# A change to a kernel

A Trainium2 kernel in raw Bass. Each change is traced through the code before it is run; then its result is given, and at the end why.

## The inputs

From the reference program:

~~~python
D_MODEL = 1024
BATCH = 1
SEQ = 1024
DEPTH = 2
DEC_BATCH = 8
DEC_SEQ = 8
PAST_LEN = 8192
PAGE_SIZE = 128
N_AB_LAYERS = (DEPTH + 1) // 2
N_CD_LAYERS = DEPTH // 2
D_A = D_MODEL // 2
CONV_A = 3
N_HEADS_B = 8
NOPE_DIM = 64
ROPE_DIM = 32
V_DIM = 64
Q_RANK = 384
KV_RANK = 256
ROPE_THETA = 10000.0
Q_BLOCK = 128
D_C = D_MODEL // 2
CONV_C = 31
D_D = D_MODEL // 2
G_D = 8
CHUNK = 128
D_FF = ((8 * D_MODEL // 3 + 255) // 256) * 256
D_IN_AB = 3 * D_A + Q_RANK + KV_RANK + ROPE_DIM
D_MIX_AB = D_A + N_HEADS_B * V_DIM
D_IN_CD = 2 * D_C + 2 * D_D
D_MIX_CD = D_C + D_D
EPS = 1e-6
NEG_INF = -1e30
SCALE_B = (NOPE_DIM + ROPE_DIM) ** -0.5
kernel_name = 'hybrid_shortconv_mla_conformer_gmlp_step'
~~~

The reference program's inputs, by name, type and shape:

~~~text
x_prompt: float32 [1, 1024, 1024]
x_sample: float32 [8, 8, 1024]
cache_ckv: float32 [1, 640, 128, 256]
cache_kpe: float32 [1, 640, 128, 32]
state_conv_a: float32 [1, 8, 2, 512]
state_conv_c: float32 [1, 8, 30, 512]
page_table: int32 [8, 64]
c_prompt: float32 [1, 1024]
c_sample: float32 [8, 1024]
w_mod: float32 [2, 1024, 6144]
b_mod: float32 [2, 6144]
norm_mix_pre: float32 [2, 1024]
norm_mix_post: float32 [2, 1024]
norm_ffn_pre: float32 [2, 1024]
norm_ffn_post: float32 [2, 1024]
w_in_ab: float32 [1, 1024, 2208]
conv_a_w: float32 [1, 3, 512]
q_norm: float32 [1, 384]
w_q_up: float32 [1, 384, 768]
kv_norm: float32 [1, 256]
w_kv_up: float32 [1, 256, 1024]
w_out_ab: float32 [1, 1024, 1024]
w_in_cd: float32 [1, 1024, 2048]
conv_c_w: float32 [1, 31, 512]
conv_c_b: float32 [1, 512]
ln_c_g: float32 [1, 512]
ln_c_b: float32 [1, 512]
ln_v_g: float32 [1, 512]
ln_v_b: float32 [1, 512]
w_spatial: float32 [1, 8, 128, 128]
b_spatial: float32 [1, 8, 128]
w_out_cd: float32 [1, 1024, 1024]
w_ffn_gate: float32 [2, 1024, 2816]
w_ffn_up: float32 [2, 1024, 2816]
w_ffn_down: float32 [2, 2816, 1024]
~~~

## The kernel

This version passes the check below. Parts that the changes do not touch are left out, as marked.

~~~python
from contextlib import ExitStack
from types import SimpleNamespace
import numpy as np
import concourse.bass as bass
from concourse import mybir
ALU = mybir.AluOpType
ACT = mybir.ActivationFunctionType
AX = mybir.AxisListType
F32 = mybir.dt.float32
F32R = mybir.dt.float32r
I32 = mybir.dt.int32
ds = bass.ds
P = 128
D = 1024
KD = D // P
# ... lines 16 to 18 left out
T = NPR + NSA
# ... lines 20 to 29 left out
FF = 2816
FG = 256
NFG = FF // FG
# ... lines 33 to 35 left out
SCALE = float(QH) ** -0.5
# ... lines 37 to 44 left out
M_SHM, M_SCM, M_GM, M_SHF, M_SCF, M_GF = 0, 8, 16, 24, 32, 40
# ... lines 46 to 53 left out
def apart(eng, passed):
    eng.sem_inc(passed, 1)
# ... lines 56 to 63 left out
def sems(nc, cm, *names):
    made = [nc.alloc_semaphore(f"{n}_{nc.next_id()}") for n in names]
    cm.owned += made
    return made
def tile(nc, cm, name, shape, dt=F32):
    return cm.enter_context(nc.sbuf_tensor(f"{name}_{nc.next_id()}", shape, dt))
def samples(ap):
    return ap[:, NPR:T].rearrange("p (b t) -> p b t", b=NB)
def stage_setup(c):
    nc = c.nc
    with Stage(nc) as cm:
# ... lines 75 to 79 left out
        loaded, ones_set, sig, act_in, turned, copied = sems(
            nc, cm, "loaded", "ones_set", "sig", "silu_c", "turned", "copied")
        block = cm.enter_context(nc.Block())
        par = [(0, 0, c.b_mod.rearrange("l (r p) -> (l r) p", p=P))]
        for r0, src in ((R_MIXPRE, c.norm_mix_pre), (R_MIXPOST, c.norm_mix_post),
                        (R_FFNPRE, c.norm_ffn_pre), (R_FFNPOST, c.norm_ffn_post),
                        (R_QN, c.q_norm), (R_KVN, c.kv_norm), (R_CB, c.conv_c_b),
                        (R_LG, c.ln_c_g), (R_LB, c.ln_c_b)):
# ... lines 88 to 92 left out
        def _(sp):
            sp.dma_start(c.cst[:, :], c.consts).then_inc(loaded, 16)
            for t, r0, src in par:
                sp.dma_start(nat[r0:r0 + src.shape[0], t, :], src).then_inc(loaded, 16)
            sp.dma_start(cn[0:1, :], c.c_prompt).then_inc(loaded, 16)
            sp.dma_start(cn[1:9, :], c.c_sample).then_inc(loaded, 16)
            sp.dma_start(san[:, :], c.state_conv_a.rearrange("l b k d -> (l b k) d")).then_inc(loaded, 16)
            sp.dma_start(scn[:, :, :], c.state_conv_c.rearrange("l (h b) k d -> (l b k) h d", h=2)
                         ).then_inc(loaded, 16)
            sp.dma_start(c.pages[:, :], c.page_table.rearrange("(o b) n -> o (b n)", o=1)).then_inc(loaded, 16)
        @block.gpsimd
        def _(pool):
            pool.memset(c.ones[:, :], 1.0).then_inc(ones_set, 1)
        @block.scalar
        def _(act):
            act.wait_ge(loaded, 16 * (n_loads))
            act.activation(csg[:, :], cn[:, :], ACT.Sigmoid).then_inc(sig, 1)
# ... lines 110 to 138 left out
def stage_modulation(c):
    nc = c.nc
    W = 512
    NPAN = 6 * D // W
    B = 3
    NGR = 2 * NPAN // B
    with Stage(nc) as cm:
        raw = [tile(nc, cm, f"w_mod{u}", [P, KD, W]) for u in range(B)]
# ... lines 147 to 150 left out
        c_hi, c_lo, hi_done, lo_done, made, copied, folded, taken, scaled, passed, pe_passed = sems(
            nc, cm, "c_hi", "c_lo", "hi_done", "lo_done", "made", "copied", "folded", "taken", "scaled", "passed",
            "pe_passed")
        block = cm.enter_context(nc.Block())
        @block.sync
        def _(sp):
            for l in range(2):
                with sp.Fori(0, NPAN // B) as i:
                    for u in range(B):
                        sp.wait_ge(lo_done, NPAN * l + B * i + u + 1)
                        apart(sp, passed)
                        sp.dma_start(raw[u][:, :, :], w_cols(c.w_mod[l], i * B * W + u * W, W)).then_inc(mod_in[u], 16)
# ... lines 163 to 174 left out
        def _(act):
            act.activation(c18[:, :, 0:9], c.cT[:, :, :], ACT.Copy).then_inc(c_hi, 1)
            def hi(i, u):
                act.wait_ge(mod_in[u], 16 * i + 16)
                act.wait_ge(made, B * i + u + 1)
                act.activation(wm[u][:, 0, :, :], raw[u][:, :, :], ACT.Copy).then_inc(hi_done, 1)
            def out(i, u):
                act.wait_ge(made, B * i + u + 4)
                act.wait_ge(folded, B * i + u + 1)
                act.activation(mt[u][:, :], c.ps[0:18, u, :], ACT.Copy).then_inc(copied, 1)
            pipeline(act, hi, 2, out)
        @block.tensor
        def _(pe):
            pe.sem_inc(made, 3)
            pe.sem_inc(folded, 3)
            pe.wait_ge(c_lo, 1)
            def products(i, u):
                pe.wait_ge(lo_done, B * i + u + 4)
# ... lines 193 to 198 left out
                ins.then_inc(made, 1)
# ... lines 200 to 209 left out
        def _(dve):
            dve.sem_inc(lo_done, 3)
            dve.sem_inc(taken, 3)
            dve.sem_inc(copied, 3)
            dve.wait_ge(c_hi, 1)
            dve.tensor_tensor(c18[:, :, 9:18], c.cT[:, :, :], c18[:, :, 0:9].bitcast(F32), ALU.subtract).then_inc(c_lo, 1)
            def lo(i, u):
                dve.wait_ge(hi_done, B * i + u + 1)
                dve.tensor_tensor(wm[u][:, 1, :, :], raw[u][:, :, :], wm[u][:, 0, :, :].bitcast(F32),
                                  ALU.subtract).then_inc(lo_done, 1)
            def bias(i, u):
# ... lines 221 to 223 left out
                dve.tensor_tensor(c.mod[:, ds(n0, 4), :], c.ps[:, B + u, 0:36].rearrange("p (n v) -> p n v", v=9),
                                  b, ALU.add).then_inc(taken, 1)
# ... lines 226 to 236 left out
def stage_load_x(c, X):
    nc = c.nc
    with Stage(nc) as cm:
        xin = [tile(nc, cm, f"x_nat{u}", [P, D]) for u in range(2)]
        xin_s = tile(nc, cm, "x_nat_s", [NSA, D])
        x_in = sems(nc, cm, "x_in0", "x_in1")
        xs_in, turned, copied = sems(nc, cm, "xs_in", "turned", "copied")
        ps = [c.ps[:, 2 * u:2 * u + 2, :].rearrange("p a (b n) -> p (a b) n", n=P) for u in range(3)]
        block = cm.enter_context(nc.Block())
        @block.sync
        def _(sp):
            sp.dma_start(xin_s[:, :], c.x_sample.rearrange("b t d -> (b t) d")).then_inc(xs_in, 16)
            with sp.Fori(0, NPR // P // 2) as i:
                for u in range(2):
                    sp.wait_ge(turned, 2 * i + u + 1)
                    sp.dma_start(xin[u][:, :], c.x_prompt[0, ds(i * 2 * P + u * P, P), :]).then_inc(x_in[u], 16)
        @block.tensor
        def _(pe):
            pe.sem_inc(turned, 2)
            with pe.Fori(0, NPR // P // 2) as i:
                for u in range(2):
                    pe.wait_ge(x_in[u], 16 * i + 16)
# ... lines 259 to 267 left out
        def _(dve):
            dve.sem_inc(copied, 2)
            with dve.Fori(0, NPR // P // 2) as i:
                for u in range(2):
                    dve.wait_ge(turned, 2 * i + u + 3)
                    dve.tensor_copy(X[:, :, ds(i * 2 * P + u * P, P)], ps[u]).then_inc(copied, 1)
            dve.wait_ge(turned, 3 + NPR // P)
            dve.tensor_copy(X[:, :, NPR:T], ps[2][:, :, 0:NSA])
def stage_store_x(c, X):
    nc = c.nc
    with Stage(nc) as cm:
        xo = [tile(nc, cm, f"y_nat{u}", [P, D]) for u in range(2)]
        y_out = sems(nc, cm, "y_out0", "y_out1")
        turned, copied = sems(nc, cm, "turned", "copied")
        block = cm.enter_context(nc.Block())
        NTL = NPR // P + 1
        @block.tensor
        def _(pe):
            for t in range(NTL):
                n = P if t < NTL - 1 else NSA
                if t >= 2:
                    pe.wait_ge(copied, t - 1)
                for k in range(KD):
                    ins = pe.transpose(c.ps[0:n, 2 * (t % 2) + k // 4, (k % 4) * P:(k % 4 + 1) * P],
                                       X[:, k, t * P:t * P + n], c.ident)
                ins.then_inc(turned, 1)
        @block.vector
        def _(dve):
            for t in range(NTL):
                n = P if t < NTL - 1 else NSA
                dve.wait_ge(turned, t + 1)
                if t >= 2:
                    dve.wait_ge(y_out[t % 2], 16 * (t // 2))
                dve.tensor_copy(xo[t % 2][0:n, :].rearrange("p (a n) -> p a n", a=2),
                                c.ps[0:n, 2 * (t % 2):2 * (t % 2) + 2, :]).then_inc(copied, 1)
        @block.sync
        def _(sp):
            for t in range(NTL):
                sp.wait_ge(copied, t + 1)
                dst = c.y_prompt[0, t * P:(t + 1) * P, :] if t < NTL - 1 else c.y_sample.rearrange("b t d -> (b t) d")
                n = P if t < NTL - 1 else NSA
                sp.dma_start(dst, xo[t % 2][0:n, :]).then_inc(y_out[t % 2], 16)
            sp.wait_ge(y_out[0], 16 * ((NTL + 1) // 2))
            sp.wait_ge(y_out[1], 16 * (NTL // 2))
def sum_quarters(pe, c, bank, sq, start, stop):
    for q in range(4):
        ins = pe.matmul(c.ps[32 * q:32 * q + 32, bank, 0:Q], c.ones[:, 0:32], sq[:, q * Q:(q + 1) * Q],
                        start=start, stop=stop, skip_group_check=True)
    return ins
def spread_quarters(pe, c, bank, packed):
    for q in range(4):
# ... lines 319 to 328 stand in the diff
        hs = tile(nc, cm, "h_samples", [P, KD, NSA])
        rs = [tile(nc, cm, f"row_scale{j}", [P, T]) for j in range(2)]
        packed = tile(nc, cm, "packed_scale", [P, Q])
        (x_in, x_out, squared, paired, summed, inverse, rooted, spread, scale_set, res_s, gated, added_dve, added_pool, pre_s, scaled,
# ... lines 333 to 345 stand in the diff
            else:
                eng.wait_ge(added_dve, k + 1 - sum(p < k for p in BY_POOL))
        def lo_set(eng, k):
            if k in BY_POOL:
                eng.wait_ge(lo_pool, BY_POOL.index(k) + 1)
            else:
                eng.wait_ge(lo_dve, k + 1 - sum(p < k for p in BY_POOL))
        @block.sync
# ... lines 354 to 359 stand in the diff
                    sp.wait_ge(added_pool, len(BY_POOL))
                sp.dma_start(spill, X[:, :, :]).then_inc(x_out, 16)
                sp.wait_ge(x_out, 16)
# ... lines 363 to 372 stand in the diff
                        added(act, k)
                    act.activation(sq[k % 4][:, :], src(k), ACT.Square, scale=D ** -0.5).then_inc(squared, 1)
                act.wait_ge(inverse, 2 * j + 2)
                act.activation(packed[:, :], packed[:, :], ACT.Sqrt).then_inc(rooted, 1)
                act.wait_ge(spread, j + 1)
                act.activation(quads(rs[j][:, :]), c.ps[:, 4 * j:4 * j + 4, 0:Q], ACT.Copy).then_inc(scale_set, 1)
            if pre:
                mb = NM * pre[0] + pre[2]
                for k in range(KD):
                    act.wait_ge(scaled, k + 1)
                    b = c.mod[:, mb + k, 0:1]
                    if k in BY_POOL:
                        act.activation(h[k % 3][:, :], h[k % 3][:, :], ACT.Identity, bias=b).then_inc(shifted, 1)
                        act.wait_ge(shifted, BY_POOL.index(k) + 1)
                        act.activation(HS[:, 0, k, 0:NPR], h[k % 3][:, :], ACT.Copy).then_inc(hi_done, 1)
                    else:
                        act.activation(HS[:, 0, k, 0:NPR], h[k % 3][:, :], ACT.Identity, bias=b).then_inc(hi_done, 1)
                act.wait_ge(pre_s, 3)
                act.activation(HS[:, 0, :, NPR:T], hs[:, :, :], ACT.Copy).then_inc(hi_done, 1)
        @block.tensor
        def _(pe):
            for j, (src, n) in enumerate(phases):
# ... lines 395 to 403 stand in the diff
        def _(dve):
            def row_scales(j):
# ... lines 406 to 412 stand in the diff
                dve.wait_ge(inverse, 2 * j + 1)
                dve.reciprocal(packed[:, :], packed[:, :]).then_inc(inverse, 1)
                dve.wait_ge(scale_set, j + 1)
            def of_samples(part, l):
                m = NM * l + part
                return c.mod[:, m:m + KD, 1:9].unsqueeze(3).broadcast_to([P, KD, NB, NT])
            def by_seq(ap):
                return ap.rearrange("p k (b t) -> p k b t", b=NB)
            if res:
                l, part = res
                m0 = NM * l + part
                row_scales(0)
# ... lines 425 to 430 stand in the diff
                    if k == 0:
# ... lines 432 to 440 stand in the diff
                j = len(phases) - 1
                row_scales(j)
                r = rs[j]
                step = Link(dve, pre_s)
                def low(k):
                    if k not in BY_POOL:
                        dve.wait_ge(hi_done, k + 1)
                        dve.scalar_tensor_tensor(out=HS[:, 1, k, 0:NPR], in0=h[k % 3][:, :], scalar=c.mod[:, mb + k, 0:1],
                                                 in1=HS[:, 0, k, 0:NPR].bitcast(F32), op0=ALU.add, op1=ALU.subtract
                                                 ).then_inc(lo_dve, 1)
                for k in range(KD):
                    if k >= 3:
                        lo_set(dve, k - 3)
                    dve.scalar_tensor_tensor(out=h[k % 3][:, :], in0=X[:, k, 0:NPR], scalar=c.mod[:, ma + k, 0:1],
# ... lines 455 to 457 left out
                    if k == 0:
                        step(dve.tensor_tensor(hs[:, :, :], X[:, :, NPR:T],
                                               r[:, NPR:T].unsqueeze(1).broadcast_to([P, KD, NSA]), ALU.mult))
                    elif k == 1:
                        step(dve.tensor_tensor(by_seq(hs[:, :, :]), by_seq(hs[:, :, :]), of_samples(p_scale, l), ALU.mult))
                    elif k == 2:
                        step(dve.tensor_tensor(by_seq(hs[:, :, :]), by_seq(hs[:, :, :]), of_samples(p_shift, l), ALU.add))
                low(KD - 1)
                dve.wait_ge(hi_done, KD + 1)
                dve.tensor_tensor(HS[:, 1, :, NPR:T], hs[:, :, :], HS[:, 0, :, NPR:T].bitcast(F32), ALU.subtract
                                  ).then_inc(lo_dve, 1)
        @block.gpsimd
        def _(pool):
            if res:
                if load is not None:
                    pool.wait_ge(x_in, 16)
                pool.wait_ge(res_s, 2)
                for k in BY_POOL:
                    pool.wait_ge(gated, k + 1)
                    pool.tensor_tensor(X[:, k, :], X[:, k, :], Y[:, k, :], ALU.add).then_inc(added_pool, 1)
            if pre:
                for k in BY_POOL:
                    pool.wait_ge(hi_done, k + 1)
                    pool.tensor_tensor(HS[:, 1, k, 0:NPR], h[k % 3][:, :], HS[:, 0, k, 0:NPR].bitcast(F32),
                                       ALU.subtract).then_inc(lo_pool, 1)
class Stream:
    def __init__(self, c, cm, K, KM=P):
        nc = c.nc
        self.c, self.K = c, K
        self.raw = [tile(nc, cm, f"w_raw{u}", [P, K, KM]) for u in range(2)]
        self.w = [tile(nc, cm, f"w_split{u}", [P, 2, K, KM], F32R) for u in range(2)]
        self.loaded = sems(nc, cm, "w_loaded0", "w_loaded1")
        self.hi_done = sems(nc, cm, "w_hi0", "w_hi1")
        self.lo_done = sems(nc, cm, "w_lo0", "w_lo1")
        self.computed, self.emptied, self.passed = sems(nc, cm, "computed", "emptied", "passed")
    def set(self, u):
        return self.c.ps[:, 4 * u:4 * u + 4, 0:Q]
    def load(self, sp, u, turn, src, m=P):
        sp.wait_ge(self.lo_done[u], turn + 1)
        apart(sp, self.passed)
        sp.dma_start(self.raw[u][:, :, 0:m], src).then_inc(self.loaded[u], 16)
    def hi(self, act, u, turn, n, m=P):
        act.wait_ge(self.loaded[u], 16 * turn + 16)
        act.wait_ge(self.computed, n + 1)
        act.activation(self.w[u][:, 0, :, 0:m], self.raw[u][:, :, 0:m], ACT.Copy).then_inc(self.hi_done[u], 1)
    def lo(self, pool, u, turn, m=P):
        pool.wait_ge(self.hi_done[u], turn + 1)
        pool.tensor_tensor(self.w[u][:, 1, :, 0:m], self.raw[u][:, :, 0:m], self.w[u][:, 0, :, 0:m].bitcast(F32),
                           ALU.subtract).then_inc(self.lo_done[u], 1)
    def start(self, pe=None, act=None, pool=None):
        if pe is not None:
            pe.sem_inc(self.computed, 2)
        if act is not None:
            act.sem_inc(self.emptied, 2)
        if pool is not None:
            pool.sem_inc(self.lo_done[0], 1)
            pool.sem_inc(self.lo_done[1], 1)
    def products(self, pe, u, turn, n, HS, m=P):
# ... lines 516 to 523 stand in the diff
                                start=(k == 0 and j == 0), stop=(k == K - 1 and j == 2))
    return ins
def w_cols(w, start, m=P):
# ... lines 527 to 537 stand in the diff
        def _(sp):
            with sp.Fori(0, NI) as i:
                for u in range(2):
                    S.load(sp, u, i, w_cols(w, i * 2 * P + u * P))
            sp.dma_start(X[:, :, :], spill).then_inc(x_in, 16)
            sp.wait_ge(x_in, 16)
        @block.gpsimd
        def _(pool):
            S.start(pool=pool)
            with pool.Fori(0, NI) as i:
                for u in range(2):
                    S.lo(pool, u, i)
        @block.tensor
        def _(pe):
            S.start(pe=pe)
            with pe.Fori(0, NI) as i:
                for u in range(2):
                    S.products(pe, u, i, 2 * i + u, HS)
        @block.scalar
        def _(act):
            S.start(act=act)
            S.hi(act, 0, 0, 0)
# ... lines 560 to 580 stand in the diff
        wd = tile(nc, cm, "wd_split", [P, 2, NF, D], F32R)
        split = [wg, wu, wd]
        sg = tile(nc, cm, "sg", [P, T])
        gu = tile(nc, cm, "gu", [P, T])
        hid = tile(nc, cm, "hid", [P, 2, NF, T], F32R)
        loaded = sems(nc, cm, "wg_in", "wu_in", "wd_in")
        hi_done = sems(nc, cm, "wg_hi", "wu_hi", "wd_hi")
# ... lines 588 to 593 stand in the diff
        def fills_before(i):
            return FIRST + PER * (i - 1)
        PLACE0 = {"g0": 0, "u0": 1, "g1": 2, "u1": 3}
        PLACE = {"g0": 0, "d": 1, "u0": 9, "g1": 10, "u1": 11}
        def at(i, what):
            if isinstance(i, int) and i == 0:
                return PLACE0[what]
# ... lines 601 to 618 stand in the diff
            if j == 0:
                eng.wait_ge(computed, at(i - 1, "g1") + 1)
            elif j == 1:
                eng.wait_ge(computed, at(i - 1, "u1") + 1)
            else:
                eng.wait_ge(computed, at(i, "d") + 8)
        def to_hi(act, j, i):
            act.wait_ge(loaded[j], 16 * i + 16)
            w_free(act, j, i)
            act.activation(split[j][:, 0, :, :], raw[j][:, :, :], ACT.Copy).then_inc(hi_done[j], 1)
        def to_lo(pool, j, i):
            pool.wait_ge(hi_done[j], i + 1)
            pool.tensor_tensor(split[j][:, 1, :, :], raw[j][:, :, :], split[j][:, 0, :, :].bitcast(F32),
                               ALU.subtract).then_inc(lo_done[j], 1)
        @block.gpsimd
# ... lines 634 to 640 stand in the diff
                to_lo(pool, 0, i)
                to_lo(pool, 1, i)
                to_lo(pool, 2, i)
        @block.scalar
        def _(act):
            def sigmoid(i, f):
                n = at(i, f"g{f}")
                act.wait_ge(computed, n + 1)
                act.wait_ge(gated, 2 * i + f + 1)
                act.activation(quads(sg[:, :]), sets[0], ACT.Sigmoid).then_inc(sig_done, 1)
# ... lines 651 to 658 stand in the diff
            to_hi(act, 0, 1)
            hidden_hi(0, 1)
            to_hi(act, 1, 1)
            def step(i, last):
                sigmoid(i, 0)
                to_hi(act, 2, i)
                hidden_hi(i, 0)
                sigmoid(i, 1)
                if not last:
                    to_hi(act, 0, i + 1)
                hidden_hi(i, 1)
                if not last:
                    to_hi(act, 1, i + 1)
            with act.Fori(1, NFG - 1) as i:
                step(i, False)
            step(NFG - 1, True)
        @block.tensor
        def _(pe):
            def free_set(n):
                if isinstance(n, int) and n < 2:
                    return
                pe.wait_ge(emptied, n - 1)
            def gate(i, f):
                n = at(i, f"g{f}")
                free_set(n)
                pe.wait_ge(lo_done[0], i + 2)
                three_pass(pe, c.ps, 0, wg, HS, KD, f * P, P).then_inc(computed, 1)
            def up(i, f):
                n = at(i, f"u{f}")
                free_set(n)
                pe.wait_ge(lo_done[1], i + 2)
                three_pass(pe, c.ps, 4, wu, HS, KD, f * P, P).then_inc(computed, 1)
            def down(i, n0, b0):
                pe.wait_ge(hid_lo, 2 * i + 2)
                pe.wait_ge(lo_done[2], i + 2)
# ... lines 694 to 700 stand in the diff
            with pe.Fori(1, NFG) as i:
                gate(i, 0)
                down(i - 1, at(i, "d"), 1)
                up(i, 0)
                gate(i, 1)
                up(i, 1)
# ... lines 707 to 712 stand in the diff
            def gate(i, f):
                dve.wait_ge(sig_done, 2 * i + f + 1)
                dve.tensor_tensor(quads(sg[:, :]), quads(sg[:, :]), sets[0], ALU.mult).then_inc(emptied, 1)
            def up(i, f):
                n = at(i, f"u{f}")
                dve.wait_ge(computed, n + 1)
                dve.wait_ge(emptied, at(i, f"g{f}") + 1)
                dve.tensor_tensor(quads(gu[:, :]), quads(sg[:, :]), sets[1], ALU.mult).then_inc(gated, 1)
            def lower(i, f):
                dve.wait_ge(hid_hi, 2 * i + f + 1)
                dve.sem_inc(emptied, 1)
                dve.tensor_tensor(hid[:, 1, f, :], gu[:, :], hid[:, 0, f, :].bitcast(F32), ALU.subtract).then_inc(hid_lo, 1)
            def down(n0, b0):
                for d in range(KD):
                    dve.wait_ge(computed, n0 + d + 1)
                    dve.tensor_tensor(quads(Y[:, d, :]), quads(Y[:, d, :]), sets[(b0 + d) % 2], ALU.add).then_inc(emptied, 1)
# ... lines 729 to 731 left out
            gate(0, 0)
            up_and_lower(0, 0)
            gate(0, 1)
            up_and_lower(0, 1)
            with dve.Fori(1, NFG) as i:
                gate(i, 0)
# ... lines 738 to 742 left out
def stage_ab_in(c, HS, ya, cq, ckv, kq):
    nc = c.nc
    w = c.w_in_ab[0]
    with Stage(nc) as cm:
        S = Stream(c, cm, KD)
# ... lines 748 to 751 left out
        conv_step, got_z, made_ya, last_set, last_turned, last_out, stored = sems(
            nc, cm, "conv_step", "got_z", "made_ya", "last_set", "last_turned", "last_out", "stored")
        block = cm.enter_context(nc.Block())
# ... lines 755 to 757 left out
        def _(sp):
            with sp.Fori(0, 2) as i:
                for s in range(6):
                    S.load(sp, s % 2, 3 * i + s // 2, w_cols(w, i * 2 * P + (order[s % 3] * DA + (s // 3) * P)))
            for s, col in enumerate(tail):
                S.load(sp, s % 2, 6 + s // 2, w_cols(w, col))
            sp.wait_ge(last_out, 1)
            sp.dma_start(c.new_a_p[0, 0], last_t[0:2, :]).then_inc(stored, 16)
            sp.dma_start(c.new_a_s[0].rearrange("b k d -> (b k) d"), last_t[2:18, :]).then_inc(stored, 16)
            sp.wait_ge(stored, 32)
        @block.gpsimd
        def _(pool):
            S.start(pool=pool)
            with pool.Fori(0, 2) as i:
                for s in range(6):
                    S.lo(pool, s % 2, 3 * i + s // 2)
            for s in range(len(tail)):
                S.lo(pool, s % 2, 6 + s // 2)
        @block.tensor
        def _(pe):
# ... lines 778 to 784 left out
            pe.wait_ge(S.emptied, 20)
# ... lines 786 to 789 left out
        def _(act):
# ... lines 791 to 793 left out
            def empty(n, u, dst, lo=0, hi=P):
                act.wait_ge(S.computed, n + 3)
                act.activation(quads(dst), S.set(u)[lo:hi], ACT.Copy).then_inc(S.emptied, 1)
# ... lines 797 to 812 left out
        def _(dve):
            dve.sem_inc(got_z, 1)
            dve.sem_inc(made_ya, 1)
            STEPS = 5
            def conv(i, e):
# ... lines 818 to 821 left out
                dve.wait_ge(S.emptied, 6 * i + 3 * e + 4)
# ... lines 823 to 835 left out
                dve.wait_ge(S.emptied, 6 * i + 3 * e + 5)
                dve.tensor_tensor(ya[:, ds(j, 1), :], to[:, None, :], y[:, None, :], ALU.mult).then_inc(made_ya, 1)
                dve.wait_ge(made_ya, j + 2)
                dve.sem_inc(conv_step, 1)
# ... lines 840 to 842 left out
            dve.sem_inc(last_set, 2)
            dve.wait_ge(last_turned, 1)
            dve.tensor_copy(last_t[:, :], c.ps[0:18, 0, 0:DA]).then_inc(last_out, 1)
def stage_ab_norms(c, ya, cq, ckv, kq, cos, sin, ctok):
    nc = c.nc
    with Stage(nc) as cm:
        sq = [tile(nc, cm, f"squares{u}", [P, T]) for u in range(3)]
# ... lines 850 to 854 left out
        tables, swapped, rope_step, turned, copied, stored, squared, summed, inverse, rooted, spread, scale_set, normed = sems(
            nc, cm, "tables", "swapped", "rope_step", "turned", "copied", "stored", "squared", "summed", "inverse",
            "rooted", "spread", "scale_set", "normed")
        block = cm.enter_context(nc.Block())
# ... lines 859 to 862 left out
        def _(sp):
            sp.dma_start(cos[64:96, :], c.rope[0]).then_inc(tables, 16)
            sp.dma_start(sin[64:96, :], c.rope[1]).then_inc(tables, 16)
            sp.wait_ge(copied, NTL)
            sp.dma_start(c.new_ckv_p[0, 0].rearrange("(t p) r -> p t r", p=P), ct[:, :, :]).then_inc(stored, 16)
            sp.dma_start(c.new_kpe_p[0, 0].rearrange("(t p) r -> p t r", p=P), kt[:, 0:NTL - 1, :]).then_inc(stored, 16)
            sp.dma_start(c.new_ckv_s[0].rearrange("b t r -> (b t) r"), ctok[:, :]).then_inc(stored, 16)
            sp.dma_start(c.new_kpe_s[0].rearrange("b t r -> (b t) r"), kt[0:NSA, NTL - 1, :]).then_inc(stored, 16)
            sp.wait_ge(stored, 64)
        @block.scalar
        def _(act):
            for n, (src, k, width, _r, _j) in enumerate(parts):
                if n >= 3:
                    act.wait_ge(summed, n - 2)
                act.activation(sq[n % 3][:, :], src[:, k, :], ACT.Square, scale=width ** -0.5).then_inc(squared, 1)
            act.wait_ge(inverse, 2)
            act.activation(packed[:, :, :], packed[:, :, :], ACT.Sqrt).then_inc(rooted, 1)
            for j in range(2):
                act.wait_ge(spread, j + 1)
                act.activation(quads(rs[j][:, :]), c.ps[:, 4 - 4 * j:8 - 4 * j, 0:Q], ACT.Copy).then_inc(scale_set, 1)
# ... lines 883 to 907 left out
        def _(dve):
# ... lines 909 to 918 left out
            def norm(n):
                src, k, _w, row, j = parts[n]
# ... lines 921 to 934 left out
def stage_attention(c, cq, ckv, kq, cos, sin, yb, qlat, qpe):
    nc = c.nc
    NQ = NPR // P
    with Stage(nc) as cm:
# ... lines 939 to 956 left out
        block = cm.enter_context(nc.Block())
        sc = [c.ps[:, 2 * u:2 * u + 2, :].rearrange("p a n -> p (a n)") for u in range(2)]
# ... lines 959 to 1045 left out
        def _(act):
            def exp(i, e, b):
# ... lines 1048 to 1052 left out
                act.activation(pr[b % 2][:, 0:n], sc[b % 2][:, 0:n], ACT.Exp, bias=st[b % 2][:, 1:2],
                               scale=SCALE, accum_out=st[b % 2][:, 2:3]).then_inc(exped, 1)
# ... lines 1055 to 1131 left out
    R = NH * NT
# ... lines 1133 to 1162 left out
        block = cm.enter_context(nc.Block())
# ... lines 1164 to 1421 left out
        (hi_done, lo_done) = sems(nc, cm, "hi_done", "lo_done")
        block = cm.enter_context(nc.Block())
        @block.scalar
        def _(act):
            for k in range(KD):
                act.activation(HS[:, 0, k, :], parts[k // KA][:, k % KA, :], ACT.Copy).then_inc(hi_done, 1)
        @block.vector
        def _(dve):
            for k in range(KD):
                dve.wait_ge(hi_done, k + 1)
                dve.tensor_tensor(HS[:, 1, k, :], parts[k // KA][:, k % KA, :], HS[:, 0, k, :].bitcast(F32),
                                  ALU.subtract).then_inc(lo_done, 1)
# ... lines 1434 to 1437 left out
        S = Stream(c, cm, KD)
# ... lines 1439 to 1445 left out
        block = cm.enter_context(nc.Block())
# ... lines 1447 to 1463 left out
        def _(pool):
            S.start(pool=pool)
            with pool.Fori(0, 2 * KA) as i:
                for u in range(2):
                    S.lo(pool, u, i)
        @block.tensor
        def _(pe):
            S.start(pe=pe)
            with pe.Fori(0, 2 * KA) as i:
                for u in range(2):
                    S.products(pe, u, i, 2 * i + u, HS)
            pe.wait_ge(S.emptied, 4 * KA + 2)
            pe.wait_ge(got_z, 2 * KA + 4)
            for k in range(KA):
                ins = pe.transpose(c.ps[0:H0 + NSA, 0, k * P:(k + 1) * P], last[:, k, :], c.ident)
            ins.then_inc(turned, 1)
# ... lines 1480 to 1545 left out
def stage_cd_norms(c, yc, U, V, HS):
# ... lines 1547 to 1549 left out
    with ExitStack() as sc:
# ... lines 1551 to 1553 left out
        with Stage(nc) as cm:
# ... lines 1555 to 1560 left out
            sq = [tile(nc, cm, f"squares{u}", [P, T]) for u in range(2)]
# ... lines 1562 to 1573 left out
            def _(sp):
                sp.dma_start(wn[:, :, :], c.w_spatial[0].rearrange("g t s -> t g s")).then_inc(w_in, 16)
                sp.dma_start(gb[:, 0, :], c.ln_v_g.partition_broadcast(P).rearrange("q l d -> q (l d)")).then_inc(w_in, 16)
                sp.dma_start(gb[:, 1, :], c.ln_v_b.partition_broadcast(P).rearrange("q l d -> q (l d)")).then_inc(w_in, 16)
                sp.wait_ge(v_set, NTL)
                sp.dma_start(c.new_v_s[0].rearrange("b t d -> (b t) d"), vn[0:NSA, NTL - 1, :]).then_inc(stored, 16)
                sp.wait_ge(stored, 16)
# ... lines 1581 to 1612 left out
            def _(act):
# ... lines 1614 to 1628 left out
                for t, n in enumerate(rows):
                    act.activation(vn[0:n, t, :], vn[0:n, t, :], ACT.Identity, bias=nmr[0:n, t:t + 1],
                                   scale=rstd[0:n, t:t + 1]).then_inc(v_normed, 1)
# ... lines 1632 to 1638 left out
            def _(dve):
# ... lines 1640 to 1652 left out
                dve.tensor_scalar(packed[:, :], c.ps[:, 7, 0:Q], EPS, None, ALU.add).then_inc(inverse, 1)
# ... lines 1654 to 1680 left out
                for k in range(KA):
                    dve.wait_ge(sig_done, k + 1)
                    dve.scalar_tensor_tensor(out=yc[:, k, :], in0=yc[:, k, :], scalar=c.par[:, 1, R_LB + k:R_LB + k + 1],
                                             in1=sq[k % 2][:, :], op0=ALU.add, op1=ALU.mult).then_inc(gated, 1)
            @block.gpsimd
            def _(pool):
                for t, n in enumerate(rows):
                    pool.wait_ge(v_scaled, t + 1)
                    pool.tensor_tensor(vn[0:n, t, :], vn[0:n, t, :], gb[0:n, 1, :], ALU.add).then_inc(v_set, 1)
        with Stage(nc) as cm:
            bias = tile(nc, cm, "b_sp", [P, KA, P])
            b_in, made, biased, gated, y_hi, y_lo, u_hi, u_lo = sems(
# ... lines 1693 to 1696 left out
            def _(sp):
                for g in range(GD):
                    e = VD * (g % 2)
                    sp.dma_start(bias[e:e + VD, g // 2, :], c.b_spatial[0, g:g + 1, :].partition_broadcast(VD)
                                 .rearrange("q a t -> q (a t)")).then_inc(b_in, 16)
            @block.tensor
            def _(pe):
                for t, n in enumerate(rows):
                    if t == NTL - 1:
                        pe.wait_ge(gated, 1)
# ... lines 1707 to 1711 left out
                    ins.then_inc(made, 1)
            @block.scalar
            def _(act):
                for k in range(KA):
                    act.activation(HS[:, 0, k, :], yc[:, k, :], ACT.Copy).then_inc(y_hi, 1)
                act.wait_ge(gated, ALL)
                for k in range(KA):
                    act.activation(HS[:, 0, KA + k, :], U[:, k, :], ACT.Copy).then_inc(u_hi, 1)
            @block.gpsimd
            def _(pool):
                for k in range(KA):
                    pool.wait_ge(y_hi, k + 1)
                    pool.tensor_tensor(HS[:, 1, k, :], yc[:, k, :], HS[:, 0, k, :].bitcast(F32), ALU.subtract
                                       ).then_inc(y_lo, 1)
                pool.wait_ge(u_hi, 1)
                pool.tensor_tensor(HS[:, 1, KA, :], U[:, 0, :], HS[:, 0, KA, :].bitcast(F32), ALU.subtract
                                   ).then_inc(u_lo, 1)
            @block.vector
            def _(dve):
                dve.wait_ge(b_in, 16 * GD)
                for t in range(NTL):
                    dve.wait_ge(made, t + 1)
                    if t < NTL - 1:
                        sv = c.ps[:, t, :].rearrange("p (k t) -> p k t", k=KA)
                        dve.tensor_tensor(sv, sv, bias[:, :, :], ALU.add).then_inc(biased, 1)
                        dve.wait_ge(biased, t + 1)
                        u = U[:, :, t * P:(t + 1) * P]
                        dve.tensor_tensor(u, u, sv, ALU.mult).then_inc(gated, 1)
                    else:
                        for k in range(KA):
                            sv = c.ps[:, 0, k * NSA:(k + 1) * NSA].rearrange("p (b t) -> p b t", b=NB)
                            bb = bias[:, k, 0:NT].unsqueeze(1).broadcast_to([P, NB, NT])
                            dve.tensor_tensor(sv, sv, bb, ALU.add).then_inc(biased, 1)
                            dve.wait_ge(biased, t + k + 1)
                            u = samples(U[:, k, :])
                            dve.tensor_tensor(u, u, sv, ALU.mult).then_inc(gated, 1)
# ... lines 1748 to 1751 left out
def build(nc, a, o):
# ... lines 1753 to 1755 left out
    spill = nc.dram_tensor("x_spill", (P, KD, T), F32).ap()
    with ExitStack() as cm:
        c.ps = cm.enter_context(nc.psum_tensor("ps", [P, 8, 512], F32))
# ... lines 1759 to 1766 left out
        c.Y = tile(nc, cm, "Y", [P, KD, T])
# ... lines 1768 to 1778 left out
        HS = tile(nc, cm, "HS", [P, 2, KD, T], F32R)
        with ExitStack() as sc:
            X = tile(nc, sc, "X_first", [P, KD, T])
            stage_load_x(c, X)
            stage_norms(c, X, HS, pre=(0, M_SCM, M_SHM), spill=spill)
        with ExitStack() as sc:
            ya = c.Y[:, 0:KA, :]
            cq = c.Y[:, KA:KA + 3, :]
            ckv = tile(nc, sc, "ckv", [P, 2, T])
            kq = c.Y[:, KA + 3, :]
            stage_ab_in(c, HS, ya, cq, ckv, kq)
            yb = tile(nc, sc, "yb", [P, KA, T])
            qlat = tile(nc, sc, "q_lat", [P, 2, NB, NH, NT])
            qpe = tile(nc, sc, "q_pe", [P, NB, NH, NT])
            ctok = tile(nc, sc, "ckv_tok_s", [NSA, KR])
            c.wkv_all = tile(nc, sc, "wkv_all", [P, 2, NH * P])
            with ExitStack() as tables:
# ... lines 1796 to 1801 left out
        finish_layer(c, HS, spill, 0, c.w_out_ab[0])
        yc = c.Y[:, 0:KA, :]
        U = c.Y[:, KA:KD, :]
        with ExitStack() as sc:
            V = tile(nc, sc, "V", [P, KA, T])
            stage_cd_in(c, HS, yc, U, V)
            stage_cd_norms(c, yc, U, V, HS)
# ... lines 1809 to 1819 stand in the diff
            stage_norms(c, X, HS, res=(l, M_GF), pre=(1, M_SCM, M_SHM), load=spill, spill=spill)
        else:
            stage_norms(c, X, HS, res=(l, M_GF), load=spill)
            stage_store_x(c, X)
def shape_constants():
    k = np.zeros((P, NC), np.float32)
# ... lines 1826 to 1865 left out
~~~

## The check

Each version is built for the chip and then run in the instruction-level simulator with its race detector on. The run must end, and the outputs must be finite and agree with the reference within bounds. A version can fail by a data race, a semaphore race, a deadlock, NaN or inf, wrong values, a read of memory that it has not written, or a refusal by the build. The simulator fills memory that was never written with NaN and refuses most reads of bytes that still belong to an earlier tile.

## Change 1, to the kernel above

~~~diff
--- before.py
+++ after.py
@@ -319,10 +319,10 @@
         ins = pe.matmul(c.ps[:, bank + q, 0:Q], c.first_rows[32 * q:32 * q + 32, :], packed[32 * q:32 * q + 32, :],
                         start=True, stop=True)
     return ins
-def stage_norms(c, X, HS, res=None, pre=None, load=None, spill=None):
+def stage_norms(c, X, HS, res=None, pre=None, load=None, spill=None, total=None, ahead=None):
     nc = c.nc
     Y = c.Y
-    BY_POOL = (1, 4, 6)
+    BY_POOL = (0, 2, 4, 6)
     with Stage(nc) as cm:
         sq = [tile(nc, cm, f"squares{u}", [P, T]) for u in range(4)]
         h = [tile(nc, cm, f"h{u}", [P, NPR]) for u in range(3)]
@@ -333,13 +333,15 @@
          shifted, hi_done, lo_dve, lo_pool) = sems(
             nc, cm, "x_in", "x_out", "squared", "paired", "summed", "inverse", "rooted", "spread", "scale_set", "res_samples", "gated", "added_dve",
             "added_pool", "pre_samples", "scaled", "shifted", "hi_done", "lo_dve", "lo_pool")
+        (ahead_in,) = sems(nc, cm, "ahead_in")
         block = cm.enter_context(nc.Block())
         phases = []
         if res:
-            phases.append((lambda k: Y[:, k, :], 2))
+            phases.append((lambda k: Y[:, k, :], 2 if total is None else KD))
         if pre:
             phases.append((lambda k: X[:, k, :], 1 if res else 2))
         groups = [KD // n for _, n in phases]
+        made = [0, KD if total is None else 0]
         def added(eng, k):
             if k in BY_POOL:
                 eng.wait_ge(added_pool, BY_POOL.index(k) + 1)
@@ -354,6 +356,9 @@
         def _(sp):
             if load is not None:
                 sp.dma_start(X[:, :, :], load).then_inc(x_in, 16)
+            if ahead is not None:
+                sp.dma_start(ahead[0][:, :, :], ahead[1]).then_inc(ahead_in, 16)
+                sp.wait_ge(ahead_in, 16)
             if spill is not None:
                 if res:
                     sp.wait_ge(added_dve, KD - len(BY_POOL))
@@ -363,10 +368,10 @@
         @block.scalar
         def _(act):
             for j, (src, n) in enumerate(phases):
-                for k in range(KD):
+                for k in range(KD if n < KD else 0):
                     held = sum(groups[:j]) + k // n - 4 // n
                     if j > 0 and k < 4:
-                        held = groups[0] - 2 + k // 2
+                        held = groups[0] - 2 + k // 2 if total is None else -1
                     if held >= 0:
                         act.wait_ge(summed, held + 1)
                     if j == 1 and res:
@@ -395,9 +400,9 @@
                 for g in range(groups[j]):
                     if n == 2:
                         pe.wait_ge(paired, sum(groups[:j]) + g + 1)
-                    else:
-                        pe.wait_ge(squared, KD * j + g + 1)
-                    sum_quarters(pe, c, 4 * j, sq[g * n % 4], g == 0, g == groups[j] - 1).then_inc(summed, 1)
+                    elif n == 1:
+                        pe.wait_ge(squared, made[j] + g + 1)
+                    sum_quarters(pe, c, 4 * j, sq[g * n % 4] if n < KD else total, g == 0, g == groups[j] - 1).then_inc(summed, 1)
                 pe.wait_ge(rooted, j + 1)
                 spread_quarters(pe, c, 4 * j, packed).then_inc(spread, 1)
         @block.vector
@@ -406,7 +411,7 @@
                 if phases[j][1] == 2:
                     for g in range(groups[j]):
                         a = 2 * g % 4
-                        dve.wait_ge(squared, KD * j + 2 * g + 2)
+                        dve.wait_ge(squared, made[j] + 2 * g + 2)
                         dve.tensor_tensor(sq[a][:, :], sq[a][:, :], sq[a + 1][:, :], ALU.add).then_inc(paired, 1)
                 dve.wait_ge(summed, sum(groups[:j + 1]))
                 dve.tensor_scalar(packed[:, :], c.ps[:, 4 * j, 0:Q], EPS, None, ALU.add).then_inc(inverse, 1)
@@ -425,6 +430,10 @@
                 step = Link(dve, res_s)
                 ys = Y[:, :, NPR:T]
                 step(dve.tensor_tensor(ys, ys, rs[0][:, NPR:T].unsqueeze(1).broadcast_to([P, KD, NSA]), ALU.mult))
+                def add(k):
+                    if k not in BY_POOL:
+                        dve.wait_ge(gated, k + 1)
+                        dve.tensor_tensor(X[:, k, :], X[:, k, :], Y[:, k, :], ALU.add).then_inc(added_dve, 1)
                 for k in range(KD):
                     dve.scalar_tensor_tensor(out=Y[:, k, 0:NPR], in0=Y[:, k, 0:NPR], scalar=c.mod[:, m0 + k, 0:1],
                                              in1=rs[0][:, 0:NPR], op0=ALU.mult, op1=ALU.mult).then_inc(gated, 1)
@@ -432,9 +441,9 @@
                         step(dve.tensor_tensor(by_seq(ys), by_seq(ys), of_samples(part, l), ALU.mult))
                         if load is not None:
                             dve.wait_ge(x_in, 16)
-                    dve.wait_ge(gated, k + 1)
-                    if k not in BY_POOL:
-                        dve.tensor_tensor(X[:, k, :], X[:, k, :], Y[:, k, :], ALU.add).then_inc(added_dve, 1)
+                    if k > 0:
+                        add(k - 1)
+                add(KD - 1)
             if pre:
                 l, p_scale, p_shift = pre
                 ma, mb = NM * l + p_scale, NM * l + p_shift
@@ -516,8 +525,8 @@
         pe.wait_ge(self.lo_done[u], turn + 2)
         pe.wait_ge(self.emptied, n + 1)
         three_pass(pe, self.c.ps, 4 * u, self.w[u], HS, self.K, 0, m).then_inc(self.computed, 1)
-def three_pass(pe, ps, bank, w, HS, K, col, m):
-    for k in range(K):
+def three_pass(pe, ps, bank, w, HS, K, col, m, k0=0, k1=None):
+    for k in range(k0, K if k1 is None else k1):
         for j, (a, b) in enumerate(((0, 0), (0, 1), (1, 0))):
             for q in range(4):
                 ins = pe.matmul(ps[0:m, bank + q, 0:Q], w[:, a, k, col:col + m], HS[:, b, k, q * Q:(q + 1) * Q],
@@ -527,11 +536,12 @@
     return w.rearrange("(k p) n -> p k n", p=P)[:, :, ds(start, m)]
 def quads(ap):
     return ap.rearrange("p (q n) -> p q n", q=4)
-def stage_out_proj(c, HS, w, X, spill):
+def stage_out_proj(c, HS, w, X, spill, total):
     nc = c.nc
     with Stage(nc) as cm:
         S = Stream(c, cm, KD)
-        (x_in,) = sems(nc, cm, "x_in")
+        sq = [tile(nc, cm, f"square{u}", [P, T]) for u in range(2)]
+        x_in, squared, added = sems(nc, cm, "x_in", "squared", "added")
         block = cm.enter_context(nc.Block())
         NI = KD // 2
         @block.sync
@@ -560,21 +570,32 @@
             S.hi(act, 1, 0, 1)
             def empty(i, u):
                 act.wait_ge(S.computed, 2 * i + u + 3)
-                act.activation(quads(c.Y[:, ds(2 * i + u, 1), :].rearrange("p a t -> p (a t)")), S.set(u),
-                               ACT.Copy).then_inc(S.emptied, 1)
+                act.activation(quads(c.Y[:, ds(2 * i + u, 1), :].rearrange("p a t -> p (a t)")), S.set(u), ACT.Copy)
+                act.wait_ge(added, 2 * i + u + 1)
+                act.activation(quads(sq[u][:, :]), S.set(u), ACT.Square, scale=D ** -0.5).then_inc(squared, 1)
+                act.wait_ge(squared, 2 * i + u + 1)
+                act.sem_inc(S.emptied, 1)
             with act.Fori(0, NI - 1) as i:
                 for u in range(2):
                     empty(i, u)
                     S.hi(act, u, i + 1, 2 * i + 2 + u)
             for u in range(2):
                 empty(NI - 1, u)
-def stage_ffn(c, HS, l):
+        @block.vector
+        def _(dve):
+            dve.memset(total[:, :], 0.0).then_inc(added, 2)
+            with dve.Fori(0, NI) as i:
+                for u in range(2):
+                    dve.wait_ge(squared, 2 * i + u + 1)
+                    dve.wait_ge(added, 2 * i + u + 2)
+                    dve.tensor_tensor(total[:, :], total[:, :], sq[u][:, :], ALU.add).then_inc(added, 1)
+def stage_ffn(c, HS, l, wg_raw):
     nc = c.nc
     wg_d, wu_d, wd_d = c.w_ffn_gate[l], c.w_ffn_up[l], c.w_ffn_down[l]
     Y = c.Y
     NF = FG // P
     with Stage(nc) as cm:
-        raw = [tile(nc, cm, "wg_raw", [P, KD, FG]), tile(nc, cm, "wu_wd_raw", [P, KD, FG])]
+        raw = [wg_raw, tile(nc, cm, "wu_wd_raw", [P, KD, FG])]
         raw.append(raw[1][:, :, :].rearrange("p k n -> p (k n)").rearrange("p (k n) -> p k n", k=NF))
         wg = tile(nc, cm, "wg_split", [P, 2, KD, FG], F32R)
         wu = tile(nc, cm, "wu_split", [P, 2, KD, FG], F32R)
@@ -588,6 +609,8 @@
         lo_done = sems(nc, cm, "wg_lo", "wu_lo", "wd_lo")
         computed, emptied, zeroed, sig_done, gated, hid_hi, hid_lo, passed = sems(
             nc, cm, "computed", "emptied", "zeroed", "sig_done", "gated", "hid_hi", "hid_lo", "passed")
+        half_hi, half_lo = sems(nc, cm, "half_hi", "half_lo")
+        HALF = KD // 2
         block = cm.enter_context(nc.Block())
         sets = [c.ps[:, 0:4, 0:Q], c.ps[:, 4:8, 0:Q]]
         PER, FIRST = 12, 4
@@ -601,18 +624,24 @@
             return i * PER + (PLACE[what] + FIRST - PER)
         @block.sync
         def _(sp):
-            with sp.Fori(0, NFG) as i:
+            def load(i, j):
+                if j == 0:
+                    sp.wait_ge(lo_done[0], i + 1)
+                elif j == 1:
+                    sp.wait_ge(lo_done[2], i + 1)
+                else:
+                    sp.wait_ge(lo_done[1], i + 2)
+                apart(sp, passed)
+                src = (w_cols(wg_d, i * FG, FG), w_cols(wu_d, i * FG, FG),
+                       wd_d[ds(i * FG, FG), :].rearrange("(k p) n -> p k n", p=P))[j]
+                sp.dma_start(raw[j][:, :, :], src).then_inc(loaded[j], 16)
+            sp.sem_inc(loaded[0], 16)
+            load(0, 1)
+            load(0, 2)
+            sp.wait_ge(half_lo, 1)
+            with sp.Fori(1, NFG) as i:
                 for j in range(3):
-                    if j == 0:
-                        sp.wait_ge(lo_done[0], i + 1)
-                    elif j == 1:
-                        sp.wait_ge(lo_done[2], i + 1)
-                    else:
-                        sp.wait_ge(lo_done[1], i + 2)
-                    apart(sp, passed)
-                    src = (w_cols(wg_d, i * FG, FG), w_cols(wu_d, i * FG, FG),
-                           wd_d[ds(i * FG, FG), :].rearrange("(k p) n -> p k n", p=P))[j]
-                    sp.dma_start(raw[j][:, :, :], src).then_inc(loaded[j], 16)
+                    load(i, j)
         def w_free(eng, j, i):
             if isinstance(i, int) and i == 0:
                 return
@@ -634,7 +663,9 @@
         def _(pool):
             for j in range(3):
                 pool.sem_inc(lo_done[j], 1)
-            to_lo(pool, 0, 0)
+            pool.wait_ge(hi_done[0], 1)
+            pool.tensor_tensor(wg[:, 1, HALF:KD, :], wg_raw[:, HALF:KD, :], wg[:, 0, HALF:KD, :].bitcast(F32),
+                               ALU.subtract).then_inc(lo_done[0], 1)
             to_lo(pool, 1, 0)
             to_lo(pool, 2, 0)
             with pool.Fori(1, NFG) as i:
@@ -651,8 +682,10 @@
             def hidden_hi(i, f):
                 act.wait_ge(gated, 2 * i + f + 2)
                 act.activation(hid[:, 0, f, :], gu[:, :], ACT.Copy).then_inc(hid_hi, 1)
-            for j in range(3):
-                to_hi(act, j, 0)
+            act.activation(wg[:, 0, 0:HALF, :], wg_raw[:, 0:HALF, :], ACT.Copy).then_inc(half_hi, 1)
+            act.activation(wg[:, 0, HALF:KD, :], wg_raw[:, HALF:KD, :], ACT.Copy).then_inc(hi_done[0], 1)
+            to_hi(act, 1, 0)
+            to_hi(act, 2, 0)
             sigmoid(0, 0)
             hidden_hi(0, 0)
             sigmoid(0, 1)
@@ -694,7 +727,10 @@
                 for d in range(KD):
                     free_set(n0 + d)
                     three_pass(pe, c.ps, 4 * ((b0 + d) % 2), wd, hid, NF, d * P, P).then_inc(computed, 1)
-            gate(0, 0)
+            pe.wait_ge(half_lo, 1)
+            three_pass(pe, c.ps, 0, wg, HS, KD, 0, P, 0, HALF)
+            pe.wait_ge(lo_done[0], 2)
+            three_pass(pe, c.ps, 0, wg, HS, KD, 0, P, HALF).then_inc(computed, 1)
             up(0, 0)
             gate(0, 1)
             up(0, 1)
@@ -707,6 +743,9 @@
             down(NFG - 1, fills_before(NFG), 0)
         @block.vector
         def _(dve):
+            dve.wait_ge(half_hi, 1)
+            dve.tensor_tensor(wg[:, 1, 0:HALF, :], wg_raw[:, 0:HALF, :], wg[:, 0, 0:HALF, :].bitcast(F32),
+                              ALU.subtract).then_inc(half_lo, 1)
             dve.memset(Y[:, :, :], 0.0).then_inc(zeroed, 1)
             dve.sem_inc(gated, 1)
             dve.wait_ge(zeroed, 1)
@@ -1809,11 +1848,16 @@
         finish_layer(c, HS, spill, 1, c.w_out_cd[0])
 def finish_layer(c, HS, spill, l, w_out):
     nc = c.nc
+    ffn = ExitStack()
+    wg_raw = tile(nc, ffn, f"wg_raw{l}", [P, KD, FG])
     with ExitStack() as sc:
         X = tile(nc, sc, f"X_mix{l}", [P, KD, T])
-        stage_out_proj(c, HS, w_out, X, spill)
-        stage_norms(c, X, HS, res=(l, M_GM), pre=(l, M_SCF, M_SHF), spill=spill)
-    stage_ffn(c, HS, l)
+        total = tile(nc, sc, f"y_squares{l}", [P, T])
+        stage_out_proj(c, HS, w_out, X, spill, total)
+        stage_norms(c, X, HS, res=(l, M_GM), pre=(l, M_SCF, M_SHF), spill=spill, total=total,
+                    ahead=(wg_raw, w_cols(c.w_ffn_gate[l], 0, FG)))
+    stage_ffn(c, HS, l, wg_raw)
+    ffn.close()
     with ExitStack() as sc:
         X = tile(nc, sc, f"X_ffn{l}", [P, KD, T])
         if l == 0:
~~~

### Trace

1. The hunks in order.
   - `stage_norms` takes `total` and `ahead`, and `BY_POOL` becomes (0, 2, 4, 6).
   - New semaphore `ahead_in`. The first phase uses n = KD when `total` is given, and `made` replaces `KD * j`.
   - SP loads `ahead[0]`.
   - ACT's square loop, `held`, PE's wait and operand, and DVE's pair wait change.
   - DVE's residual adds move one k later through `add`.
   - `three_pass` takes `k0`, `k1`.
   - `stage_out_proj` adds `sq`, `squared`, `added`, a Square on ACT and a DVE accumulation into `total`.
   - `stage_ffn` takes `wg_raw` and splits the first gate weight in halves (`half_hi`, `half_lo`). SP's turn 0 is unrolled.
   - `finish_layer` allocates `wg_raw` and `total`.

2. Counts in `stage_norms` with `total` and `pre`. `phases` carries n = 8 and n = 1, so `groups` = [1, 8] and `made` = [0, 0]. ACT squares nothing for j = 0. For j = 1 and k < 4, `held` = -1, and the four `sq` tiles are fresh. At k = 4, `held` = 1 + 4 - 4 = 1, so ACT waits `summed` 2, which is phase 1 group 0, the reader of `sq[0]`. At k = 7 it waits 5, which is group 3, the reader of `sq[3]`. PE waits `squared` g + 1, from 1 to 8. DVE waits `summed` 1, then 9. The slots and counts agree.

3. The other calls. With `res` and `pre` and no `total`, `groups` = [4, 8] and `made` = [0, 8], which equals the old `KD * j`. With `pre` only, n = 2 and `made[0]` = 0. At j = 1 and k < 4, `held` is 2 + k // 2 as before. Nothing differs.

4. Could PE read `total` too early, since the n = 8 branch has no wait? `total` is written in `stage_out_proj`, an earlier Stage. `sum_quarters` runs once with start and stop true into bank 0, and all 128 partitions and 1088 columns were set there. The end-of-block ordering that `c.Y` also depends on orders it.

5. `BY_POOL` = (0, 2, 4, 6) in the residual. DVE handles 1, 3, 5, 7. `added(eng, 1)` waits 2 - 1 = 1, and k = 7 waits 8 - 4 = 4. SP waits 4 and 4. Pool waits `res_s` 2 and `gated` k + 1, and for k = 0 `gated` 1 is issued before the second `step`. Does DVE's `add(1)` see the sample columns? It runs at k = 2 after `wait_ge(gated, 2)`, and that increment's instruction follows the second `step` on the same strict FIFO queue. `x_in` is waited at k = 0 before any DVE add. `add(7)` closes the loop after `gated` 8. DVE's later read of X for `pre` follows `scale_set`, which follows all `squared`, which follow every `added`.

6. `BY_POOL` in `pre`. For k = 0 ACT shifts `h[0]` in place, waits `shifted` 1, writes HS and increments `hi_done` to 1; Pool then makes the low part. DVE at k = 3 waits `lo_pool` 1 before `h[0]` is rewritten. At k = 4 it waits `lo_dve` 1 for tile 1, and at k = 7 `lo_pool` 3 for tile 4. The calls to `low` for k < 7 lie in the left-out lines 455 to 457, which the diff leaves alone; 7 is still a DVE tile. The sample low part waits `hi_done` 9.

7. `ahead`. SP starts the copy into `wg_raw` and waits 16 before the stage ends. `wg_raw` is allocated outside both stages and closed after `stage_ffn`, in last-in first-out order. So the first FFN read of `wg_raw` has a writer under that same tile.

8. Space. Norms: Y, HS and X are 139,264 bytes; `sq` 17,408, `h` 12,288, `hs` 2,048, `rs` 8,704, `packed` 1,088, `wg_raw` 8,192, `total` 4,352, together 193,344. The FFN already took 196,096 (Y and HS 104,448, raw 16,384, splits 49,152, `sg` and `gu` 8,704, `hid` 17,408) beside the same constants. `stage_out_proj` comes to 185,088. The peak does not rise.

9. `stage_out_proj`, with n = 2i + u. `added` goes to 2 at the memset. ACT n = 0 waits 1 and n = 1 waits 2. At n = 2, rewriting `sq[0]`, it waits 3, which is DVE's add of n = 0. At n = 7 it waits 8, the add of n = 5. DVE waits `squared` n + 1 and `added` n + 2, so each read of `total` follows the previous write. No cycle forms between ACT and DVE: of ACT's squares add n needs only square n, and of DVE's adds square n needs only add n - 2.

10. The Copy into Y lost its increment. Can PE overwrite the bank while it reads? PE waits `emptied` n + 1, which is 3 for n = 2. ACT raises it by `sem_inc` after `wait_ge(squared, n + 1)`, and the Square comes after the Copy. The Trainium skill's PSUM page warns that a bare sequencer increment is not a completion signal, and that an increment attached to an engine instruction is. Here the bare one stands behind the Square's own completion, and that page calls ScalarE's queue strict FIFO. The two reads of the bank are on one engine, so no collision arises between them.

11. Is `then_inc(added, 2)` legal? The skill's overview gives compute increments as 1. The printed code primes by 2 and 3 only through `sem_inc`. A refusal does not follow from the lines, but a little doubt stays.

12. FFN load counts. `sp.sem_inc(loaded[0], 16)` replaces the first copy; nobody waits for 16 there now. The first wait is `to_hi(act, 0, 1)` at 32, met only by this and the copy of turn 1, issued later on SP. The skill's DMA page says a DMA semaphore must be 0 at first DMA use, so this increment is unusual; with the full count waited for, the arithmetic still means all data landed.
    `load(0, 1)` waits `lo_done[2]` 1, primed. `load(0, 2)` waits `lo_done[1]` 2, from `to_lo(pool, 1, 0)`. SP then waits `half_lo`, and turn 1 waits `lo_done[0]` 2, so both halves of `wg_raw` are read before it is overwritten. At i = 10, `lo_done[0]` 11 is ten turns plus the primer.

13. FFN halves. ACT writes rows 0:4 then 4:8 of `wg[:, 0]`. DVE waits `half_hi` and Pool waits `hi_done[0]` 1. PE waits `half_lo` for k = 0 to 3, then `lo_done[0]` 2 for k = 4 to 7. `start` is true only at k = 0 and `stop` only at k = 7, one group in banks 0 to 3 with the increment on its last matmul. `computed` is still 1 after it. Turn 1's rewrites of `wg` wait on `computed`, hence on both halves. DVE's extra work precedes the Y memset and waits only on ACT, so no cycle appears.

14. The riskiest new access is PE's overwrite of the bank that the unmarked Copy reads, closed by `act.wait_ge(squared, 2 * i + u + 1)` ahead of `sem_inc`. The increments of 2 and 16 are unusual, though no printed line makes them fail. The forecast is a pass.

Verdict before the run: it passes the check (chance of passing: 77 in 100).

### Result

The version passed the check.

## Why change 1 passed

A near version failed with a data race:

~~~text
RaceCondition: Single-core race (core 0)
WRITE(wg_raw0_6124) without proper synchronization with prior op READ(wg_raw0_6124) which is DVE instruction #1744, but this WRITE is only synchronized with DVE instructions through #1743. The current op is SDMA packets on HWDGE queue of SP (qSPDynamicHW) engines 0,1,2,3,4,5,6,7,8,9,10,11,12,13,14,15 (#620 on engine 0).
Prior Instruction I-8208 : DVE TensorTensor wait:S[half_hi_6818]>=1 out=[dt.float32r@wg_split_6795_set+2048:[[4096, 128], [1, 1024]]] in=[dt.float32@wg_raw0_6124_set:[[2048, 128], [1, 1024]], dt.float32@wg_split_6795_set:[[4096, 128], [1, 1024]]] op=AluOpType.subtract  update:S[half_lo_6819]++1
[cut]
~~~

From that version to this one:

~~~diff
--- before.py
+++ after.py
@@ -639,4 +639,5 @@
             load(0, 1)
             load(0, 2)
+            sp.wait_ge(half_lo, 1)
             with sp.Fori(1, NFG) as i:
                 for j in range(3):
~~~

The weakest place is the refill of `wg_raw`. Before the change `to_lo(pool, 0, 0)` read all of it, so the wait on `lo_done[0]` at 2 covered every low-part reader. Now Pool reads only `HALF:KD`. DVE reads `0:HALF` and signals `half_lo`. At turn 1 `load(i, 0)` waits `lo_done[0]` 2, which is the primed 1 plus Pool's subtract. Pool waits on `hi_done[0]`, an ACT increment, and nothing in that chain includes DVE's subtract. The earlier waits of `load(0, 1)` and `load(0, 2)` are met by Pool as well.

`sp.wait_ge(half_lo, 1)` before the loop supplies the missing edge. Without it the message names exactly this pair: the SP queue's WRITE of `wg_raw0_6124` against a READ by the DVE TensorTensor that waits on `half_hi` and updates `half_lo`. The operand `[1, 1024]` in rows of 2048 is the first half, 4 × 256. The write is "only synchronized with DVE instructions through #1743", one short of #1744.

The rule, from the code and message, is that a wait covers only the readers behind its increments. The PE's own wait on `half_lo` does not order SP. With the line added, the version passed.

The trace in hindsight. The forecast was right. Step 12 decided it: "SP then waits `half_lo`, and turn 1 waits `lo_done[0]` 2", which covers both readers. Recounted: 193,344, 196,096 and 185,088 bytes, `added` 8 at n = 7, and the wait of 11 at i = 10 all hold. Step 14 named the bank overwrite as riskiest; the near run points to the `wg_raw` refill. Step 6 leaned on left-out lines 455 to 457, and step 4 on the left-out ordering at the end of a Stage. The result settles, for the build and simulator, the doubts over `then_inc(added, 2)` and the primed `loaded[0]`; the skill's statement that a DMA semaphore must be 0 at first use remains not run on a chip.

To carry over. When one engine's read of a buffer is split between two engines, check that both engines' reads stand behind the increments that the DMA which refills the buffer waits for, since the old semaphore may now cover only its own part.
